# A change to a kernel

A Trainium2 kernel in Tile. Each change is traced through the code before it is run; then its result is given, and at the end why.

## The inputs

From the reference program:

~~~python
D_MODEL = 1024
BATCH = 1
SEQ = 512
DEPTH = 1
DEC_BATCH = 8
DEC_SEQ = 4
PAST_LEN = 1024
PAGE_SIZE = 128
SSM_HEADS = 8
SSM_HEAD_DIM = 64
D_SSM = SSM_HEADS * SSM_HEAD_DIM
SSM_GROUPS = 2
D_STATE = 64
CONV_W = 4
CONV_DIM = D_SSM + 2 * SSM_GROUPS * D_STATE
SSD_CHUNK = 128
NSA_HEADS = 8
NSA_KV_HEADS = 2
HEAD_DIM = 64
D_NSA = NSA_HEADS * HEAD_DIM
KV_DIM = NSA_KV_HEADS * HEAD_DIM
N_KV_PROJ = 6
CMP_STRIDE = 16
CMP_BLOCK = 2 * CMP_STRIDE
CMP_HIDDEN = 128
SEL_BLOCK = 64
SEL_TOP_N = 16
WINDOW = 512
Q_BLOCK = 64
N_BRANCH = 3
ROPE_THETA = 10000.0
D_FF = 2816
D_MIX = D_SSM + D_NSA
IN_SPLITS = (D_SSM, CONV_DIM, SSM_HEADS, D_NSA, N_KV_PROJ * KV_DIM, NSA_HEADS * N_BRANCH)
IN_OFFSETS = tuple(int(v) for v in np.cumsum(IN_SPLITS)[:-1])
D_IN = sum(IN_SPLITS)
ALPHA = (2.0 * DEPTH) ** 0.25
BETA = (8.0 * DEPTH) ** -0.25
LN_EPS = 1e-5
RMS_EPS = 1e-5
NEG_INF = -1e30
kernel_name = "hymba_ssd_nsa_macaron_deepnorm_step"
~~~

The reference program's inputs, by name, type and shape:

~~~text
x_prompt: float32 [1, 512, 1024]
x_sample: float32 [8, 4, 1024]
cache_k_cmp: float32 [1, 80, 128, 2, 64]
cache_v_cmp: float32 [1, 80, 128, 2, 64]
cache_k_slc: float32 [1, 80, 128, 2, 64]
cache_v_slc: float32 [1, 80, 128, 2, 64]
cache_k_win: float32 [1, 8, 512, 2, 64]
cache_v_win: float32 [1, 8, 512, 2, 64]
state_ssm: float32 [1, 8, 8, 64, 64]
state_conv: float32 [1, 8, 3, 768]
page_table: int32 [8, 8]
w_in: float32 [1, 1024, 2592]
b_gate: float32 [1, 24]
conv_w: float32 [1, 4, 768]
conv_b: float32 [1, 768]
dt_bias: float32 [1, 8]
a_log: float32 [1, 8]
d_skip: float32 [1, 8]
ssm_norm_w: float32 [1, 512]
cmp_k_w1: float32 [1, 32, 64, 128]
cmp_k_w2: float32 [1, 128, 64]
cmp_k_pe: float32 [1, 32, 64]
cmp_v_w1: float32 [1, 32, 64, 128]
cmp_v_w2: float32 [1, 128, 64]
cmp_v_pe: float32 [1, 32, 64]
w_out: float32 [1, 1024, 1024]
ln1_g: float32 [1, 1024]
ln1_b: float32 [1, 1024]
ln2_g: float32 [1, 1024]
ln2_b: float32 [1, 1024]
ln3_g: float32 [1, 1024]
ln3_b: float32 [1, 1024]
ffn1_w_gate: float32 [1, 1024, 2816]
ffn1_w_up: float32 [1, 1024, 2816]
ffn1_w_down: float32 [1, 2816, 1024]
ffn2_w_gate: float32 [1, 1024, 2816]
ffn2_w_up: float32 [1, 1024, 2816]
ffn2_w_down: float32 [1, 2816, 1024]
~~~

## The kernel

This version passes the check below. Parts that the changes do not touch are left out, as marked.

~~~python
import math
from contextlib import ExitStack
from itertools import chain
import numpy as np
import concourse.bass as bass
import concourse.tile as tile
from concourse import mybir
from concourse._compat import with_exitstack
import concourse._compat as _compat
def _warn_once_fixed(msg, *args, **kwargs):
    kwargs.pop("level", None)
_compat.warn_once_per_call_stack = _warn_once_fixed
# ... lines 13 to 15 left out
except Exception:
    pass
# ... lines 18 to 25 left out
HT = HP + HS
# ... lines 27 to 32 left out
GELU_C = math.sqrt(2.0 / math.pi)
def _consts():
# ... lines 35 to 38 left out
    c["triu"] = (p[:, None] <= p[None, :])
# ... lines 40 to 42 left out
    same = tok[:, None] // 4 == tok[None, :] // 4
# ... lines 44 to 60 left out
    sel = np.zeros((128, 2, 128))
    for qd in range(2):
        sel[qd * 16 + b_of * 4 + t_of, qd, p] = 1.0
    c["sel"] = sel.reshape(128, 256)
    hh = g_of * 4 + p % 4
    c["hm"] = np.repeat(hh[:, None] == np.arange(8)[None, :], 3, 1)
# ... lines 67 to 71 left out
    for qd in range(2):
        for t in range(4):
            s = qd * 16 + b_of * 4 + t
            cum[s, qd, p] = (t <= l32) & (g8 < 2)
# ... lines 76 to 97 left out
P_COLS = [("g1", 8), ("b1", 8), ("g2", 8), ("b2", 8), ("g3", 8), ("b3", 8), ("cw", 24), ("cb", 6),
# ... lines 99 to 113 left out
class Weights:
    def __init__(self, nc, pool, units, dma):
        self.nc, self.pool, self.units, self.dma, self.n = nc, pool, units, dma, 0
    def get(self, eng=None):
        nc, ap = self.nc, self.units[self.n]
        self.n += 1
        _, nk, m = ap.shape
# ... lines 121 to 128 left out
def step_kernel(ctx, tc, I, O, stop=99):
    nc = tc.nc
    MUL, ADD, SUB, MAX = OP.mult, OP.add, OP.subtract, OP.max
    PS = bass.MemoryType.PSUM
# ... lines 133 to 183 left out
    def gemm(ps, wt, rhs, nk, k0=0, start=True, stop=True, m=128):
        hi, lo = wt
        rh, rl = rhs
        for k in range(nk):
            b = start and k == 0
            e = stop and k == nk - 1
            nc.tensor.matmul(ps, hi[:, k, :m], rh(k0 + k), start=b, stop=False)
            nc.tensor.matmul(ps, hi[:, k, :m], rl(k0 + k), start=False, stop=False)
            nc.tensor.matmul(ps, lo[:, k, :m], rh(k0 + k), start=False, stop=e)
# ... lines 193 to 199 left out
    class Norm:
        def __init__(self, pool, g, b, n, eps, to_x=True):
            self.g, self.b, self.eps, self.to_x = g, b, eps, to_x
            self.n = n
            self.m0 = pool.tile([128, 2, HT], F32, name="ln_m0")
            self.accS = keep.tile([128, 2, HT], F32, name=f"accS{n}", tag="accS")
            self.accQ = keep.tile([128, 2, HT], F32, name=f"accQ{n}", tag="accQ")
            self.y = []
# ... lines 208 to 214 stand in the diff
            last = d == KD - 1
            q = pool.tile([128, 2, HT], F32, name="ln_q", bufs=2)
            if h.start == 0:
                if self.to_x:
                    new_x(d)
                else:
                    self.y.append(keep.tile([128, 2, HT], F32, name=f"y{d}", tag=f"XH{d}"))
            eng = nc.vector if last else nc.gpsimd
            nc.vector.tensor_tensor(s[:, h], s[:, h], self.m0[:, h], op=SUB)
            nc.scalar.activation(q[:, h], s[:, h], AF.Square)
            if self.to_x:
                nc.scalar.activation(XH[d][:, h, :HT], s[:, h], AF.Identity, scale=self.g[:, d:d + 1])
                nc.vector.scalar_tensor_tensor(XL[d][:, h, :HT], s[:, h], self.g[:, d:d + 1],
                                               f32(XH[d])[:, h, :HT], op0=MUL, op1=SUB)
            else:
                nc.vector.tensor_scalar(self.y[d][:, h], s[:, h], self.g[:, d:d + 1], None, op0=MUL)
            for acc, v in ((self.accS, s), (self.accQ, q)):
                if d == 0:
                    nc.vector.tensor_copy(acc[:, h], v[:, h])
                else:
                    eng.tensor_tensor(acc[:, h], v[:, h], acc[:, h], op=ADD)
            if self.to_x and h.start == 0:
                for j, col in enumerate((self.g, self.b)):
                    o = (slice(None), 0, slice(HT + j, HT + j + 1))
                    nc.scalar.activation(XH[d][o], col[:, d:d + 1], AF.Copy)
                    nc.vector.tensor_tensor(XL[d][o], col[:, d:d + 1], f32(XH[d])[o], op=SUB)
        def stats(self, pool, psum, halves=(0, 1), tag="st"):
            if 0 in halves:
# ... lines 243 to 253 stand in the diff
                nc.vector.scalar_tensor_tensor(v[:, 0], pq[:, :HT], 1.0 / D, mq[:, 1], op0=MUL, op1=SUB)
                nc.vector.tensor_scalar(v[:, 0], v[:, 0], 0.0, None, op0=MAX)
                nc.scalar.activation(v[:, 1], v[:, 0], AF.Sqrt, bias=self.eps)
                nc.vector.reciprocal(self.rstd[:, h], v[:, 1])
                nc.vector.scalar_tensor_tensor(self.nmr[:, h], mq[:, 0], -1.0, self.rstd[:, h], op0=MUL, op1=MUL)
        def fold(self, ps, h, cw, out, pool):
            m = cw.shape[0]
            if h == 0:
                nc.vector.tensor_copy(cw, ps[:m, HT:HT + 2])
            t = pool.tile([128, HT], F32, name="fold_t", bufs=2)
            nc.vector.tensor_tensor(t[:m], ps[:m, :HT], self.rstd[:m, h], op=MUL)
# ... lines 265 to 271 left out
    def ffn(pre, post, last):
        with tc.tile_pool(name="ffn", bufs=1) as fp, tc.tile_pool(name="ffn_ps", bufs=1, space=PS) as pp:
            hH = fp.tile([128, KF, 2, HT], F32R, name="hH")
            hL = fp.tile([128, KF, 2, HT], F32R, name="hL")
            with tc.tile_pool(name="ffn_g", bufs=1) as gp:
                for f in range(KF):
                    sg = {}
                    for which in range(2):
                        wt = W.get()
                        cw = gp.tile([128, 2], F32, name="cw", bufs=4)
                        for h in range(2):
                            ps = pp.tile([128, 512], F32, name="mm", bufs=4)
                            rh, rl, n = xcols(h, pre is not None)
                            gemm(ps[:, :n], wt, (rh, rl), KD)
                            if f == 0 and which == 0 and h == 0 and pre is not None:
                                pre.stats(gp, pp)
                            if pre is None:
                                src = ps[:, :HT]
                            else:
                                src = gp.tile([128, HT], F32, name="fold_o", bufs=2)
                                pre.fold(ps, h, cw, src, gp)
                            if which == 0:
                                sg[h] = gp.tile([128, HT], F32, name="sg", bufs=3)
                                if pre is None:
                                    nc.scalar.activation(sg[h], src, AF.Silu)
                                else:
                                    nc.scalar.activation(sg[h], src, AF.Silu, bias=cw[:, 1:2])
                            else:
                                hf = gp.tile([128, HT], F32, name="hf", bufs=2)
                                if pre is None:
                                    nc.vector.tensor_tensor(hf, src, sg[h], op=MUL)
                                else:
                                    nc.vector.scalar_tensor_tensor(hf, src, cw[:, 1:2], sg[h], op0=ADD, op1=MUL)
                                split(hH[:, f, h], hL[:, f, h], hf)
            with tc.tile_pool(name="ffn_d", bufs=1) as dp:
                nrm = Norm(dp, *post, eps4, to_x=not last)
                for d in range(KD):
# ... lines 309 to 313 left out
                    ps = [pp.tile([128, 512], F32, name="mm", bufs=4) for _ in range(2)]
                    wts = [W.get() for _ in range(3)]
                    def down(i, h):
                        gemm(ps[h][:, :HT], wts[i], (lambda k: hH[:, k, h], lambda k: hL[:, k, h]),
                             min(8, KF - 8 * i), 8 * i, start=i == 0, stop=i == 2)
                    def residual(h):
                        nc.vector.scalar_tensor_tensor(t[:, h], t[:, h], 2.0 * ALPHA, ps[h][:, :HT],
                                                       op0=MUL, op1=ADD)
                    if d < KD - 1:
# ... lines 323 to 327 left out
                        if d == 0:
                            nrm.mean0(t, dp, pp)
# ... lines 330 to 353 left out
    n1 = ffn(None, (pcol("g1"), pcol("b1"), 1), False)
# ... lines 355 to 363 left out
    def gelu2(x, pool, n):
        p = x.shape[0]
        a = pool.tile([128, n], F32, name="ge_a", bufs=1)
        nc.scalar.activation(a[:p], x, AF.Square)
        nc.vector.tensor_scalar(a[:p], a[:p], 0.044715, 1.0, op0=MUL, op1=ADD)
        nc.vector.tensor_tensor(a[:p], a[:p], x, op=MUL)
# ... lines 370 to 376 stand in the diff
            for j, (gen, k) in enumerate(parts):
# ... lines 378 to 393 stand in the diff
            S.dta = mp.tile([128, 5, 8], F32, name="dta")
            S.qbd = mp.tile([128, 2, 4, 32], F32, name="qbd")
            S.newk = mp.tile([128, 2, 2, HS], F32, name="newk")
            S.vcat = mp.tile([128, 2, 2, HS], F32, name="vcat")
            S.peb = mp.tile([128, 2], F32, name="peb")
            S.zero = mp.tile([128, 1], F32, name="zero")
            S.kcT = mp.tile([128, 8, 64], F32, name="kcT")
            S.vcS = mp.tile([128, 4, 128], F32, name="vcS")
            S.triu = mp.tile([128, 128], F32, name="triu")
            nc.vector.memset(S.zero, 0.0)
# ... lines 404 to 409 stand in the diff
            cst(vrf[:, 8:9], "sub16")
            nc.vector.tensor_copy(vrf[:, 0:8], S.vrow)
# ... lines 412 to 417 stand in the diff
                S.KcH = ap.tile([128, 2, 32], F32R, name="KcH")
                S.KcL = ap.tile([128, 2, 32], F32R, name="KcL")
                S.V = ap.tile([128, 2, 4, 2, 64], F32, name="V")
                S.Vc = ap.tile([32, 2, 64], F32, name="Vc")
# ... lines 422 to 427 left out
                cst(S.anyc, "anyc")
                nc.vector.tensor_copy(S.idb, ident)
                with ExitStack() as e:
                    gp = pool(e, "mixa")
# ... lines 432 to 444 stand in the diff
            S.z = xp_.tile([128, 4, 2, HT], F32, name="z")
            with ExitStack() as e:
                gp = pool(e, "mixe", side="right")
# ... lines 448 to 454 stand in the diff
            with ExitStack() as e:
                gp = pool(e, "mixf")
                n2 = Norm(gp, pcol("g2"), pcol("b2"), 2, eps1)
                mH = [gp.tile([128, 2, HT], F32R, name=f"mH{k}") for k in range(8)]
                mL = [gp.tile([128, 2, HT], F32R, name=f"mL{k}") for k in range(8)]
                for h in range(2):
                    for k in range(8):
# ... lines 462 to 466 left out
                        else:
                            split(hi, lo, S.om[:, k - 4, h])
                for d in range(KD):
                    t = S.pages.tile([128, 2, HT], F32, name="res0", tag="pg", bufs=6)
                    n1.value(d, t, gp, nc.gpsimd if d % 2 else nc.vector)
# ... lines 472 to 484 stand in the diff
    def proj(n1, gp, pp, out=None, m=128, tag="sc", bufs=3, lo=nc.gpsimd):
        wt = W.get(lo)
        if out is None:
            t = gp.tile([128, 2, HT], F32, name="pj_u", bufs=2)
# ... lines 489 to 495 left out
        for h in range(2):
            ps = pp.tile([128, 512], F32, name="pj", tag=tag, bufs=bufs)
            rh, rl, n = xcols(h, True)
            gemm(ps[:m, :n], wt, (rh, rl), KD, m=m)
            if not n1.extra_done:
                n1.extra_done = True
                n1.stats(gp, pp, tag="tp")
            if h == 0:
                nc.vector.tensor_copy(cw[:m], ps[:m, HT:HT + 2])
                nc.gpsimd.tensor_scalar(base[:m], n1.nmr[:m], cw[:m, 0:1], cw[:m, 1:2], op0=MUL, op1=ADD)
            nc.vector.tensor_tensor(t[:m, h], ps[:m, :HT], n1.rstd[:m, h], op=MUL)
# ... lines 507 to 509 left out
    def proj_kvq(n1, S, gp, pp):
# ... lines 511 to 519 left out
        for name in ("kc", "vc", "q0", "q1", "q2", "q3", "ks", "kw", "vs", "vw"):
            t = IN_TILES.index(name)
            u = proj(n1, gp, pp, lo=nc.vector if name == "kc" else nc.gpsimd)
# ... lines 523 to 548 left out
            elif name in ("vs", "vw"):
                br = int(name == "vw")
                nc.vector.tensor_copy(S.vcat[:, :, br], v[:, :, HP:])
                pt = pp.tile([128, 4, 2, 64], F32, name="tp", bufs=2)
# ... lines 553 to 555 left out
            else:
# ... lines 557 to 571 left out
                if i == 3:
                    proj_gates(n1, S, gp, pp)
    def compress_prompt(S, cT, gp, pp):
        w2 = pcol("w2")
        for kv in range(2):
# ... lines 577 to 579 left out
            ps = pp.tile([128, 2, 128], F32, name="mm", bufs=2)
            for half in range(2):
                gemm(ps[:, half, :66], W.get(nc.gpsimd), (lambda s: cH[:, s], lambda s: cL[:, s]), 8)
# ... lines 583 to 585 left out
            nc.vector.tensor_copy(t, ps[:, 0, 64:66])
            nc.vector.tensor_tensor(S.peb[:, kv:kv + 1], t[:, 0:1], ps[:, 1, 65:66], op=ADD)
            x = gp.tile([128, 2, 32], F32, name="cp_x", bufs=2)
            nc.scalar.activation(x, ps[:, 0, :64].rearrange("p (g n) -> p g n", g=2), AF.Identity,
                                 bias=S.peb[:, kv:kv + 1])
            nc.vector.tensor_tensor(x[:, :, :31], x[:, :, :31],
                                    ps[:, 1, :64].rearrange("p (g n) -> p g n", g=2)[:, :, 1:], op=ADD)
            ge = gelu2(x.rearrange("p g n -> p (g n)"), gp, 64)
            po = pp.tile([128, 512], F32, name="tp", bufs=2)
# ... lines 595 to 612 left out
    def proj_gates(n1, S, gp, pp):
        dgT = proj(n1, gp, pp, m=32)
        dg = gp.tile([128, 5, 32], F32, name="dg")
        nc.gpsimd.memset(dg, 0.0)
        pt = pp.tile([128, 5, 32], F32, name="tp", bufs=2)
# ... lines 618 to 626 left out
        nc.vector.tensor_tensor(e, dg[:, :, 8:32], bg[:, None, :].to_broadcast([128, 5, 24]), op=ADD)
        nc.scalar.activation(e, e, AF.Exp, scale=-1.0)
        nc.vector.tensor_scalar(e, e, 1.0, None, op0=ADD)
        nc.vector.reciprocal(S.G, e)
# ... lines 631 to 634 left out
        nc.vector.tensor_tensor(x, dg[:, :, 0:8], pcol("dtb")[:, None, :].to_broadcast([128, 5, 8]), op=ADD)
# ... lines 636 to 649 left out
        nc.vector.tensor_tensor(S.dt, x, c, op=ADD)
# ... lines 651 to 653 left out
        nc.vector.tensor_tensor(S.dta, S.dt, al[:, None, :].to_broadcast([128, 5, 8]), op=MUL)
    def proj_x(n1, S, gp, pp):
        stc = gp.tile([128, 6, 24], F32, name="stc")
        nc.sync.dma_start(stc, I["stc"])
        half = gp.tile([128, 30], F32, name="cv_half")
        nc.vector.tensor_scalar(half[:, :24], pcol("cw"), 0.5, None, op0=MUL)
        nc.vector.tensor_scalar(half[:, 24:], pcol("cb"), 0.5, None, op0=MUL)
        for i in range(6):
            hp_ = gp.tile([128, 3 + 512], F32, name="hist_p", tag="e", bufs=3)
            hs = gp.tile([128, 8, 7], F32, name="hist_s", bufs=2)
            nc.vector.memset(hp_[:, 0:3], 0.0)
            nc.vector.tensor_copy(hs[:, :, 0:3], stc[:, i].rearrange("p (b k) -> p b k", k=3))
            us = gp.tile([128, 2, HS], F32, name="hist_u", bufs=2)
            proj(n1, gp, pp, ((hp_[:, 3:].rearrange("p (h c) -> p h c", h=2), slice(0, HP)),
                              (us, slice(HP, HT))), tag="mm", bufs=2)
            nc.vector.tensor_copy(hs[:, :, 3:], us.rearrange("p h (b t) -> p (h b) t", t=4))
            nc.sync.dma_start(O["pconv"][:, i], hp_[:, 512:])
            nc.sync.dma_start(O["sconv"][:, i], hs[:, :, 4:])
            accs = ((S.xs[:, i], lambda k: hp_[:, k:k + 512]),
                    (S.xq[:, i].rearrange("p (b t) -> p b t", t=4), lambda k: hs[:, :, k:k + 4]))
            e = gp.tile([128, 2, HT], F32, name="si_e", bufs=1).rearrange("p a b -> p (a b)")
            for (acc, src), n in zip(accs, (512, 32)):
                w = [half[:, i * 4 + k:i * 4 + k + 1] for k in range(4)]
                nc.scalar.activation(acc, src(0), AF.Identity, scale=w[0], bias=half[:, 24 + i:25 + i])
                taps = (1, 2, 3)
                if n == 512:
                    taps = (2, 3)
                    nc.scalar.activation(e[:, :n], src(1), AF.Copy, scale=w[1])
                    padd(acc, acc, e[:, :n])
                for k in taps:
                    nc.vector.scalar_tensor_tensor(acc, src(k), w[k], acc, op0=MUL, op1=ADD)
            e = gp.tile([128, 2, HT], F32, name="si_e", bufs=1).rearrange("p a b -> p (a b)")
            for acc, n in ((S.xs[:, i], 512), (S.xq[:, i], 32)):
                nc.scalar.activation(e[:, :n], acc, AF.Tanh)
                nc.vector.scalar_tensor_tensor(acc, e[:, :n], 1.0, acc, op0=ADD, op1=MUL)
            yield
    def proj_z(n1, S, gp, pp, i):
        z = S.z[:, i]
        proj(n1, gp, pp, ((z, slice(0, HT)),), tag="mm", bufs=2)
# ... lines 693 to 695 left out
    def attend_prompt(S, gp, pp):
        def bank():
            return pp.tile([128, 512], F32, name="sc", bufs=3)
        def turn():
            return pp.tile([128, 512], F32, name="tp", bufs=2)
        def compressed(qt):
            s = bank()[:, 0:256].rearrange("p (h c) -> p h c", h=8)
            nc.tensor.matmul(s, S.idb, S.mk[:, qt][:, None, :].to_broadcast([128, 8, 32]), start=True, stop=False)
# ... lines 704 to 710 left out
            nc.vector.tensor_tensor(p, s, m[:, :, None].to_broadcast([128, 8, 32]), op=SUB)
# ... lines 712 to 714 left out
            nc.vector.tensor_tensor(m, m, S.G[:, qt].rearrange("p (h b) -> p h b", b=3)[:, :, 0], op=MUL)
            if qt == 0:
                nc.vector.tensor_scalar(m, m, S.anyc[:, 0:1], None, op0=MUL)
            pmul(p, p, m[:, :, None].to_broadcast([128, 8, 32]))
            return p
        def probs(qt, h, br):
# ... lines 721 to 735 left out
            nc.vector.tensor_tensor(m[:, 1:2], m[:, 1:2], S.G[:, qt, h * 3 + 1 + br:h * 3 + 2 + br], op=MUL)
            nc.gpsimd.tensor_scalar(p, p, m[:, 1:2], S.zero, op0=MUL, op1=ADD)
            return p
        for qt in range(4):
            pc = compressed(qt)
            n = qt + 1
            for hp in range(4):
                g = hp // 2
                if hp % 2 == 0:
                    pv = pp.tile([128, 4, 128], F32, name="pv", bufs=1)
# ... lines 746 to 750 left out
                def outs(v, t, start=False, stop=False):
                    for hh in range(2):
                        nc.tensor.matmul(pv[hh * 64:hh * 64 + 64, hp % 2], v, t[:, hh], start=start, stop=stop)
# ... lines 754 to 764 left out
                if hp % 2:
                    o = S.om[:, hp - 1:hp + 1, qt // 2, (qt % 2) * 128:(qt % 2) * 128 + 128]
                    nc.scalar.activation(o, pv[:, 0:2], AF.Copy)
                yield
    def ssd(n1, S, gp, pp):
        chunks = ssd_prompt(S, gp, pp)
        yield from ssd_sample(S, gp, pp)
        for c in range(4):
            yield next(chunks)
            proj_z(n1, S, gp, pp, c)
# ... lines 775 to 778 left out
    def ssd_prompt(S, gp, pp):
# ... lines 780 to 783 left out
        ec = None
        for c in range(4):
            xc = S.xs[:, :, c * 128:c * 128 + 128]
            td = gp.tile([128, 8, 128], F32, name="td")
            dc = S.dta[:, c]
# ... lines 789 to 801 stand in the diff
            nc.scalar.activation(bt, pt[:, :128], AF.Copy)
            tail = gp.tile([128, 8], F32, name="tail")
            nc.scalar.activation(tail, pt[:, 128:136], AF.Exp)
# ... lines 805 to 824 stand in the diff
                ec = gp.tile([128, 4, 128], F32, name="ecs", tag="e", bufs=3)
# ... lines 826 to 832 stand in the diff
                nc.tensor.matmul(o, xdt[:, h], w[:, h], start=True, stop=c == 0)
# ... lines 834 to 840 stand in the diff
            if c == 0:
                nc.vector.tensor_copy(state, up)
            else:
                nc.vector.tensor_tensor(state, state, ec[:, :, 127:128].to_broadcast([128, 4, 64]), op=MUL)
                nc.vector.tensor_tensor(state, state, up, op=ADD)
            t = xc[:, 0:4]
            pmul(t, t, dsk[:, :, None].to_broadcast([128, 4, 128]))
            for g in range(2):
                nc.vector.tensor_tensor(t[:, g * 2:g * 2 + 2], t[:, g * 2:g * 2 + 2], y[g], op=ADD)
            yield
        nc.sync.dma_start(O["pssm"], state)
    def ssd_sample(S, gp, pp):
        dsk = pcol("dsk")
        triS = gp.tile([32, 32], F32, name="triS")
        ltS = gp.tile([32, 32], F32, name="ltS")
        oneB = gp.tile([32, 8], F32, name="oneB")
        cumr = gp.tile([32, 256], F32, name="cumr")
        gm = gp.tile([128, 8], F32, name="gm")
        rep = gp.tile([8, 128], F32, name="rep")
        hsel = gp.tile([8, 4], F32, name="hsel")
        for t_, k, rows in ((triS, "triuS", 32), (ltS, "ltS", 32), (oneB, "oneB", 32), (cumr, "cumr", 32),
                            (gm, "gm", 128), (rep, "rep", 8), (hsel, "hsel", 8)):
# ... lines 863 to 875 stand in the diff
        for qd in range(2):
            nc.tensor.matmul(pt[:, 144 + 8 * qd:152 + 8 * qd], cumr[:, qd * 128:qd * 128 + 128], dds,
                             start=True, stop=True)
        bs = gp.tile([32, 2, 64], F32, name="bs")
        nc.vector.tensor_copy(bs, pt[:32, :128].rearrange("p (g n) -> p g n", g=2))
# ... lines 881 to 886 left out
        nc.vector.tensor_tensor(er.rearrange("p q g r -> p q (g r)"), er.rearrange("p q g r -> p q (g r)"),
                                gm[:, None, :].to_broadcast([128, 2, 8]), op=MUL)
        sc = gp.tile([128, 2, 4], F32, name="sc_s")
        nc.vector.tensor_tensor(sc, er[:, :, 0], er[:, :, 1], op=ADD)
        xt = gp.tile([32, 8, 64], F32, name="xt_s", tag="xt")
# ... lines 892 to 912 stand in the diff
        ys = gp.tile([128, 4, 32], F32, name="ys")
        pmul(ys, xq[:, 0:4], dsk[:, :, None].to_broadcast([128, 4, 32]))
        nc.vector.tensor_tensor(ys, ys, y[:, :, :32], op=ADD)
        cbd = gp.tile([128, 8, 32], F32, name="cbd")
        nc.gpsimd.memset(cbd, 0.0)
        for g in range(2):
# ... lines 919 to 934 stand in the diff
                for g in range(2):
                    src = pt[:, rh * 128:rh * 128 + 128].rearrange("p (b x) -> p b x", b=4)[:, :, g * 4:g * 4 + 4]
                    o = ys[:, g * 2 + rh, qd * 16:qd * 16 + 16].rearrange("p (b l) -> p b l", l=4)
                    nc.vector.tensor_tensor(o, o, src, op=ADD)
        nc.vector.tensor_copy(S.xq[:, 0:4], ys)
# ... lines 940 to 946 stand in the diff
        for gr in range(4):
            if gr % 2 == 0:
# ... lines 949 to 957 stand in the diff
            nc.sync.dma_start(O["sssm"][:, gr], h0b)
            yield
    def ssd_norm(S, h, gp, pp):
        zp, zs = S.z[:, :, h, :HP], S.z[:, :, h, HP:]
        nc.vector.tensor_tensor(zp, zp, S.xs[:, 0:4, h * HP:h * HP + HP], op=MUL)
        nc.vector.tensor_tensor(zs, zs, S.xq[:, 0:4, h * HS:h * HS + HS], op=MUL)
        sq = gp.tile([128, 4, HT], F32, name="rm_q", tag="td", bufs=1)
# ... lines 965 to 971 stand in the diff
        nc.vector.tensor_tensor(S.z[:, :, h], S.z[:, :, h], sm[:, None, :].to_broadcast([128, 4, HT]), op=MUL)
    last_page = []
    def page_group(S, src, b):
        with ExitStack() as e:
            if len(last_page) > 8:
                e.enter_context(tc.issue_after(last_page[-5]))
            _, at = nc.values_load_multi_w_load_instructions(
                ptab[0:1, b * 8:b * 8 + 8], engines=(mybir.EngineType.SP,), min_val=0, max_val=NPAGE - 1,
                skip_runtime_bounds_check_because="the table holds numbers of the pool's pages")
        t = S.pages.tile([128, 8, 128], F32, name="pg", bufs=6)
# ... lines 982 to 985 left out
    def compress_sample(S, gp, pp):
        w2 = pcol("w2")
        for kv in range(2):
            wts = [W.get() for half in range(2)]
            for pr in range(4):
# ... lines 991 to 998 left out
                ps = pp.tile([128, 2, 2, 2, 64], F32, name="mm", bufs=2)
                for half in range(2):
                    def cols(t):
                        return lambda s: t[:, :, s].rearrange("p i g n -> p g i n")
                    gemm(ps[:, half].rearrange("p g b n -> p (g b n)"), wts[half], (cols(cH), cols(cL)), 8)
                x = gp.tile([128, 2, 2, 64], F32, name="cs_x", bufs=1)
                nc.scalar.activation(x, ps[:, 0], AF.Identity, bias=S.peb[:, kv:kv + 1])
                nc.vector.tensor_tensor(x[:, :, :, :63], x[:, :, :, :63], ps[:, 1, :, :, 1:], op=ADD)
                ge = gelu2(x.rearrange("p g b n -> p (g b n)"), gp, 256)
                po = pp.tile([128, 512], F32, name="tp", bufs=2)
# ... lines 1009 to 1017 left out
        S.ahead = [page_group(S, I["kslc"], b) for b in range(4)]
    def attend_sample(S, gp, pp):
        cn = {}
        for k, w, rows in (("mnew", 4, 128), ("mwin", 4, 128), ("sel", 256, 32), ("hm", 24, 128), ("bdm", 4, 128),
                           ("jidx", 16, 128), ("bo4", 128, 128)):
# ... lines 1023 to 1045 stand in the diff
                for br in range(2):
                    nc.tensor.matmul(pt[r, 64 + 4 * br:68 + 4 * br], q, S.newk[:, qd, br, b * 4:b * 4 + 4],
                                     start=True, stop=True)
            sn = gp.tile([128, 72], F32, name="as_sn", bufs=2)
            nc.vector.tensor_copy(sn, pt[:, :72])
            p = gp.tile([128, 1028 + 516], F32, name="as_p", bufs=1)
            ps = scores()
            kw = [window("kwin", pr) for pr in range(2)]
            for b in range(4):
                r, q, _ = rows(b)
                nc.tensor.matmul(ps[r], q, kw[b // 2][:, b % 2], start=True, stop=True)
            nc.scalar.activation(p[:, 1028:1540], ps, AF.Copy)
            nc.vector.tensor_tensor(p[:, 1028:1032], p[:, 1028:1032], cn["mwin"], op=ADD)
            nc.vector.tensor_tensor(p[:, 1540:1544], sn[:, 68:72], cn["mnew"], op=ADD)
            yield
            sc = [scores() for part in range(2)]
            for b in range(4):
                r, q, bb = rows(b)
                kt = S.ahead[bb] if bb < 4 else page_group(S, I["kslc"], bb)
                for part in range(2):
                    nc.tensor.matmul(sc[part][r], q, kt[:, part * 4:part * 4 + 4], start=True, stop=True)
            yield
            m = gp.tile([128, 3], F32, name="as_m", bufs=2)
            sm = gp.tile([128, 3], F32, name="as_s", bufs=2)
            pc = gp.tile([128, 2, 64], F32, name="as_pc", bufs=2)
            nc.gpsimd.memset(pc, 0.0)
            nc.vector.reduce_max(m[:, 0:1], sn[:, 0:63], axis=AX.X, negate=True)
            nc.scalar.activation(pc[:, 0, 0:63], sn[:, 0:63], AF.Exp, bias=m[:, 0:1],
# ... lines 1074 to 1080 stand in the diff
            im = gp.tile([128, 16], F32, name="as_im", bufs=2)
            nc.vector.tensor_reduce(im, ic.rearrange("p (j k) -> p j k", k=4), axis=AX.X, op=ADD)
            nc.vector.tensor_tensor(im[:, 1:16], im[:, 1:16], ic[:, 3:63:4], op=ADD)
            mn = gp.tile([128, 2], F32, name="as_mn", bufs=2)
            nc.vector.tensor_reduce(mn[:, 0:1], im[:, 1:15], axis=AX.X, op=OP.min)
            cd = gp.tile([128, 16], F32, name="as_cd", bufs=2)
            nc.vector.tensor_scalar(cd[:, 1:15], im[:, 1:15], mn[:, 0:1], None, op0=OP.is_equal)
            nc.vector.tensor_tensor(cd[:, 1:15], cd[:, 1:15], cn["jidx"][:, 1:15], op=MUL)
            nc.vector.tensor_reduce(mn[:, 1:2], cd[:, 1:15], axis=AX.X, op=MAX)
            nc.vector.tensor_scalar(cd, cn["jidx"], mn[:, 1:2], NEG, op0=OP.is_equal, op1=MUL)
            for part in range(2):
                j = slice(part * 8, part * 8 + 8)
                nc.vector.tensor_tensor(p[:, :1024].rearrange("p (t j s) -> p j s t", j=16, s=8)[:, j],
                                        sc[part].rearrange("p (j s t) -> p j s t", j=8, s=8),
                                        cd[:, j, None, None].to_broadcast([128, 8, 8, 8]), op=ADD)
            nc.vector.tensor_tensor(p[:, 1024:1028], sn[:, 64:68], cn["mnew"], op=ADD)
# ... lines 1097 to 1111 left out
            for br, a in enumerate((1024, 1540)):
                nc.vector.tensor_tensor(pn[:, br], cn["bdm"][:, :, None].to_broadcast([128, 4, 4]),
                                        p[:, a:a + 4][:, None, :].to_broadcast([128, 4, 4]), op=MUL)
            yield
            T = gp.tile([128, 14, 128], F32, name="as_T", bufs=1)
            srcs = [p[:, i * 128:i * 128 + 128] for i in range(8)]
            srcs += [p[:, 1028 + i * 128:1028 + i * 128 + 128] for i in range(4)]
# ... lines 1119 to 1125 stand in the diff
                if a < 12:
                    (nc.scalar.copy if a % 8 else nc.vector.tensor_copy)(T[:, a:a + n], pt[:, :n])
# ... lines 1128 to 1139 stand in the diff
                vt = S.pages.tile([128, 8, 128], F32, name="pg", bufs=6)
                nc.gpsimd.indirect_dma_start(
                    out=vt.rearrange("p a b -> p (a b)"), out_offset=None, in_=I["vslc"],
                    in_offset=bass.IndirectOffsetOnAxis(ap=S.vrow[:, bb:bb + 1], axis=0))
                if b % 2 == 0:
                    vw = window("vwin", b // 2)
                for i in range(8):
                    nc.tensor.matmul(oc[r], T[:, i, r], vt[:, i], start=False, stop=False)
                for i in range(4):
                    nc.tensor.matmul(oc[r], T[:, 8 + i, r], vw[:, b % 2, i * 128:i * 128 + 128], start=False, stop=False)
                k = slice((bb % 2) * 64, (bb % 2) * 64 + 63)
# ... lines 1151 to 1157 stand in the diff
                src = pt[g * 64:g * 64 + 64, 0].rearrange("p (b g t r) -> p b g t r", b=4, g=2, t=4)[:, :, g, :, r]
                dst = S.om[(h % 2) * 64:(h % 2) * 64 + 64, h // 2, qd, HP:].rearrange("p (b t) -> p b t", t=4)
                (nc.scalar.copy if h % 2 else nc.vector.tensor_copy)(dst, src)
            yield
    n2 = mix(n1)
    if stop <= 2:
        return
    ffn(n2, (pcol("g3"), pcol("b3"), 3), True)
# ... lines 1166 to 1171 left out
def _layout(x):
# ... lines 1173 to 1189 left out
    par = dict(cw=x["conv_w"][0].reshape(4, 6, 128).transpose(2, 1, 0).reshape(128, 24), cb=_cols(x["conv_b"][0]),
# ... lines 1191 to 1196 left out
    o["par"] = np.concatenate([par[k] for k, _ in P_COLS], 1)
# ... lines 1198 to 1206 left out
    o["h0a"] = h0.transpose(1, 5, 0, 2, 3, 4).reshape(128, 8, 256)
    o["h0b"] = h0.transpose(3, 4, 1, 2, 0, 5).reshape(128, 4, 8, 64)
# ... lines 1209 to 1214 left out
def _unlay(o):
# ... lines 1216 to 1231 left out
    pm = o["pssm"].reshape(2, 64, 4, 64).transpose(0, 2, 3, 1)
    out.append(pm.reshape(1, 1, 8, 64, 64))
# ... lines 1234 to 1243 left out
    I = {k: nc.dram_tensor(f"in_{k}", a.shape, mybir.dt.from_np(a.dtype), kind="ExternalInput").ap()
         for k, a in arrays.items()}
# ... lines 1246 to 1250 left out
~~~

## The check

Each version is built for the chip and then run in the instruction-level simulator with its race detector on. The run must end, and the outputs must be finite and agree with the reference within bounds. A version can fail by a data race, a semaphore race, a deadlock, NaN or inf, wrong values, a read of memory that it has not written, or a refusal by the build. The simulator fills memory that was never written with NaN and refuses most reads of bytes that still belong to an earlier tile. Tile gives a tile its slot at its first write; tiles of one tag take their slots in the order in which the code first writes them, while other ready work may be reordered; a deadlock over slots is found when the kernel is built.

## Change 1, to the kernel above

~~~diff
--- before.py
+++ after.py
@@ -208,7 +208,7 @@
             self.extra_done = False
         def mean0(self, s, pool, psum, tag="st"):
             for h in range(2):
-                pm = psum.tile([128, 512], F32, name="ln_ps", tag=tag, bufs=2 if tag == "tp" else 1)
+                pm = psum.tile([128, 512], F32, name="ln_ps", tag=tag, bufs=1 if tag == "st" else 2)
                 nc.tensor.matmul(pm[:, :HT], ones, s[:, h], start=True, stop=True)
                 nc.scalar.activation(self.m0[:, h], pm[:, :HT], AF.Copy, scale=1.0 / 128)
         def tile(self, d, s, pool, h=slice(0, 2)):
@@ -243,11 +243,11 @@
                 self.rstd = keep.tile([128, 2, HT], F32, name=f"rstd{self.n}", tag="rstd")
                 self.nmr = keep.tile([128, 2, HT], F32, name=f"nmr{self.n}", tag="nmr")
             for h in halves:
-                pm = psum.tile([128, 512], F32, name="ln_ps", tag=tag, bufs=2 if tag == "tp" else 1)
+                pm = psum.tile([128, 512], F32, name="ln_ps", tag=tag, bufs=1 if tag == "st" else 2)
                 nc.tensor.matmul(pm[:, :HT], ones, self.accS[:, h], start=True, stop=True)
                 mq = pool.tile([128, 2, HT], F32, name="ln_mq", bufs=1)
                 nc.scalar.activation(mq[:, 0], pm[:, :HT], AF.Copy, scale=1.0 / D)
-                pq = psum.tile([128, 512], F32, name="ln_ps2", tag=tag, bufs=2 if tag == "tp" else 1)
+                pq = psum.tile([128, 512], F32, name="ln_ps2", tag=tag, bufs=1 if tag == "st" else 2)
                 nc.tensor.matmul(pq[:, :HT], ones, self.accQ[:, h], start=True, stop=True)
                 v = pool.tile([128, 2, HT], F32, name="ln_v", bufs=1)
                 nc.vector.tensor_tensor(mq[:, 1], mq[:, 0], mq[:, 0], op=MUL)
@@ -370,7 +370,7 @@
         nc.scalar.activation(a[:p], a[:p], AF.Tanh, scale=GELU_C)
         nc.vector.scalar_tensor_tensor(a[:p], a[:p], 1.0, x, op0=ADD, op1=MUL)
         return a
-    def weave(*parts):
+    def weave(*parts, finish=True):
         n = max(k for _, k in parts)
         done = [0] * len(parts)
         for i in range(n):
@@ -378,16 +378,16 @@
                 while done[j] * n < (i + 1) * k:
                     next(gen, None)
                     done[j] += 1
-        for gen, _ in parts:
-            for _ in gen:
-                pass
+        if finish:
+            for gen, _ in parts:
+                for _ in gen:
+                    pass
     def mix(n1):
         class S:
             pass
         def pool(es, name, **kw):
             return es.enter_context(tc.tile_pool(name=name, bufs=1, **kw))
         with ExitStack() as es:
-            pp = pool(es, "mix_ps", space=PS)
             mp = pool(es, "mix")
             S.G = mp.tile([128, 5, 24], F32, name="G")
             S.dt = mp.tile([128, 5, 8], F32, name="dt")
@@ -404,6 +404,7 @@
             nc.gpsimd.memset(S.qbd, 0.0)
             cst(S.triu, "triu")
             S.pages = pool(es, "pages")
+            om_ = pool(es, "mix_o")
             S.vrow = mp.tile([128, 8], I32, name="vrow")
             vrf = mp.tile([128, 9], F32, name="vrf")
             nc.gpsimd.dma_start(S.vrow, I["ptabv"])
@@ -412,6 +413,7 @@
             nc.vector.tensor_scalar(vrf[:, 0:8], vrf[:, 0:8], 16.0, vrf[:, 8:9], op0=MUL, op1=ADD)
             nc.vector.tensor_copy(S.vrow, vrf[:, 0:8])
             with ExitStack() as ea:
+                pp = pool(ea, "mix_ps", space=PS)
                 ap = pool(ea, "att", side="right")
                 S.QS = ap.tile([128, 8, 512], F32R, name="QS")
                 S.K = ap.tile([128, 2, 2, 2, 512], F32R, name="K")
@@ -432,13 +434,13 @@
                     proj_kvq(n1, S, gp, pp)
                 if stop <= 1.2:
                     return
-                op_ = pool(es, "mix_o")
-                S.om = op_.tile([128, 4, 2, HT], F32, name="om")
+                S.om = om_.tile([128, 4, 2, HT], F32, name="om")
                 with ExitStack() as e:
                     gp = pool(e, "mixb")
                     weave((attend_prompt(S, gp, pp), 16), (compress_sample(S, gp, pp), 4))
                 if stop <= 1.3:
                     return
+            pp = pool(es, "mix_ps2", space=PS)
             xp_ = pool(es, "mix_x")
             S.xs = xp_.tile([128, 6, 512], F32, name="xs")
             S.xq = xp_.tile([128, 6, 32], F32, name="xq")
@@ -448,7 +450,7 @@
                 att = attend_sample(S, gp, pp)
                 with ExitStack() as e2:
                     gp2 = pool(e2, "mixc")
-                    weave((proj_x(n1, S, gp2, pp), 6), (att, 5))
+                    weave((proj_x(n1, S, gp2, pp), 7), (att, 5), finish=False)
                     weave((ssd(n1, S, gp2, pp), 10), (att, 7))
             if stop <= 1.5:
                 return
@@ -472,13 +474,13 @@
                     wt = W.get()
                     s = gp.tile([128, 2, HT], F32, name="res", bufs=2)
                     for h in range(2):
-                        ps = pp.tile([128, 512], F32, name="mm", tag="sc", bufs=3)
+                        ps = pp.tile([128, 512], F32, name="mm", tag=("mm", "as")[h], bufs=2)
                         gemm(ps[:, :HT], wt, (lambda k: mH[k][:, h], lambda k: mL[k][:, h]), KD)
                         nc.vector.scalar_tensor_tensor(s[:, h], t[:, h], ALPHA, ps[:, :HT], op0=MUL, op1=ADD)
                         if d == KD - 1:
                             n2.tile(d, s, gp, slice(h, h + 1))
                     if d == 0:
-                        n2.mean0(s, gp, pp, "tp")
+                        n2.mean0(s, gp, pp, "sd")
                     if d < KD - 1:
                         n2.tile(d, s, gp)
         return n2
@@ -789,13 +791,13 @@
             for h in range(8):
                 eng = nc.gpsimd if h % 2 else nc.vector
                 eng.tensor_scalar(td[:, h], S.triu, dc[:, h:h + 1], S.zero, op0=MUL, op1=ADD)
-            pt = pp.tile([128, 512], F32, name="tp", bufs=2)
+            pt = pp.tile([128, 512], F32, name="sd", bufs=2)
             for i in range(4):
                 nc.tensor.transpose(pt[:, i * 128:i * 128 + 128], xc[:, i], ident)
             xdt = gp.tile([128, 8, 64], F32, name="xdt")
             nc.vector.tensor_tensor(xdt, pt.rearrange("p (h d) -> p h d", h=8),
                                     S.dt[:, c][:, :, None].to_broadcast([128, 8, 64]), op=MUL)
-            pt = pp.tile([128, 512], F32, name="tp", bufs=2)
+            pt = pp.tile([128, 512], F32, name="sd", bufs=2)
             nc.tensor.transpose(pt[:, :128], xc[:, 4], ident)
             nc.tensor.matmul(pt[:, 128:136], lt, dc, start=True, stop=True)
             bt = gp.tile([128, 128], F32, name="bt")
@@ -805,20 +807,20 @@
             xt = gp.tile([128, 8, 64], F32, name="xt")
             pmul(xt, xdt, tail[:, :, None].to_broadcast([128, 8, 64]))
             cbm = gp.tile([128, 2, 128], F32, name="cbm")
+            cb = (pt[:, 256:384], pp.tile([128, 512], F32, name="cb", tag="mm", bufs=2)[:, :128])
             for g in range(2):
-                cb = pp.tile([128, 512], F32, name="cb", tag="pv", bufs=1)[:, :128]
                 r = slice(g * 64, g * 64 + 64)
-                nc.tensor.matmul(cb, xc[r, 4], xc[r, 5], start=True, stop=True)
-                nc.vector.tensor_tensor(cbm[:, g], cb, S.triu, op=MUL)
+                nc.tensor.matmul(cb[g], xc[r, 4], xc[r, 5], start=True, stop=True)
+                nc.vector.tensor_tensor(cbm[:, g], cb[g], S.triu, op=MUL)
             w = gp.tile([128, 8, 128], F32, name="wdec")
             for a in range(2):
-                sg = pp.tile([128, 4, 128], F32, name="sg", tag="tp", bufs=2)
+                sg = pp.tile([128, 4, 128], F32, name="sg", tag="sd", bufs=2)
                 nc.tensor.matmul(sg, lt, td[:, a * 4:a * 4 + 4], start=True, stop=True)
                 nc.scalar.activation(w[:, a * 4:a * 4 + 4], sg, AF.Exp)
                 nc.vector.tensor_tensor(w[:, a * 4:a * 4 + 4], w[:, a * 4:a * 4 + 4],
                                         cbm[:, a:a + 1].to_broadcast([128, 4, 128]), op=MUL)
             if c > 0:
-                pe_ = pp.tile([128, 4, 128], F32, name="tp", bufs=2)
+                pe_ = pp.tile([128, 4, 128], F32, name="sd", bufs=2)
                 for g in range(2):
                     nc.tensor.matmul(pe_[g * 64:g * 64 + 64], ones[:, :64], td[:, g * 4:g * 4 + 4],
                                      start=True, stop=True)
@@ -826,7 +828,7 @@
                 nc.scalar.activation(ec, pe_, AF.Exp)
                 cs = gp.tile([128, 4, 128], F32, name="cs", tag="e", bufs=3)
                 pmul(cs, ec, xc[:, 5][:, None, :].to_broadcast([128, 4, 128]))
-            y = [pp.tile([128, 2, 128], F32, name="y", tag="sc", bufs=3) for _ in range(2)]
+            y = [pp.tile([128, 2, 128], F32, name="y", bufs=2) for _ in range(2)]
             for h in range(8):
                 g = h // 4
                 o = y[g][(h % 2) * 64:(h % 2) * 64 + 64, (h % 4) // 2]
@@ -834,7 +836,7 @@
                 if c > 0:
                     r = slice(g * 64, g * 64 + 64)
                     nc.tensor.matmul(o, state[r, h % 4], cs[r, h % 4], start=False, stop=True)
-            up = pp.tile([128, 512], F32, name="up", tag="pv", bufs=1)[:, :256].rearrange("p (a b) -> p a b", a=4)
+            up = pp.tile([128, 512], F32, name="up", tag="sd", bufs=2)[:, :256].rearrange("p (a b) -> p a b", a=4)
             for g in range(2):
                 nc.tensor.matmul(up[g * 64:g * 64 + 64], bt[:, g * 64:g * 64 + 64], xt[:, g * 4:g * 4 + 4],
                                  start=True, stop=True)
@@ -863,13 +865,13 @@
             cst(t_, k, rows=rows)
         xq = S.xq
         ds_, dds = S.dt[:32, 4], S.dta[:32, 4]
-        pt = pp.tile([128, 512], F32, name="tp", bufs=2)
+        pt = pp.tile([128, 512], F32, name="sd", bufs=2)
         for i in range(4):
             nc.tensor.transpose(pt[:32, i * 128:i * 128 + 128], xq[:, i], ident)
         xd = gp.tile([32, 8, 64], F32, name="xd_s", tag="xdt")
         nc.vector.tensor_tensor(xd, pt[:32].rearrange("p (h d) -> p h d", h=8),
                                 ds_[:, :, None].to_broadcast([32, 8, 64]), op=MUL)
-        pt = pp.tile([128, 512], F32, name="tp", bufs=2)
+        pt = pp.tile([128, 512], F32, name="sd", bufs=2)
         nc.tensor.transpose(pt[:32, :128], xq[:, 4], ident)
         nc.tensor.matmul(pt[:32, 128:136], ltS, dds, start=True, stop=True)
         nc.tensor.matmul(pt[:8, 136:144], dds, oneB, start=True, stop=True)
@@ -892,21 +894,21 @@
         pmul(xt, xd, tl[:, :, None].to_broadcast([32, 8, 64]))
         tds = gp.tile([32, 8, 32], F32, name="td_s", tag="td")
         pmul(tds, triS[:, None, :].to_broadcast([32, 8, 32]), dds[:, :, None].to_broadcast([32, 8, 32]))
-        sg = pp.tile([128, 4, 128], F32, name="sg", tag="tp", bufs=2)
+        sg = pp.tile([128, 4, 128], F32, name="sg", tag="sd", bufs=2)
         sgs = sg[:32].rearrange("p a b -> p (a b)")[:, 0:256]
         nc.tensor.matmul(sgs, ltS, tds, start=True, stop=True)
         cbm = gp.tile([32, 2, 32], F32, name="cbm_s")
+        cb = (pt[:32, 256:288], sg[:32, 2, :32])
         for g in range(2):
-            cb = pp.tile([128, 512], F32, name="cb", tag="pv", bufs=1)[:, :128]
             r = slice(g * 64, g * 64 + 64)
-            nc.tensor.matmul(cb[:32, :32], xq[r, 4], xq[r, 5], start=True, stop=True)
-            nc.vector.tensor_tensor(cbm[:, g], cb[:32, :32], triS, op=MUL)
+            nc.tensor.matmul(cb[g], xq[r, 4], xq[r, 5], start=True, stop=True)
+            nc.vector.tensor_tensor(cbm[:, g], cb[g], triS, op=MUL)
         ws = gp.tile([32, 8, 32], F32, name="w_s", tag="wdec")
         nc.scalar.activation(ws.rearrange("p a b -> p (a b)"), sgs, AF.Exp)
         for g in range(2):
             nc.vector.tensor_tensor(ws[:, g * 4:g * 4 + 4], ws[:, g * 4:g * 4 + 4],
                                     cbm[:, g:g + 1].to_broadcast([32, 4, 32]), op=MUL)
-        y = pp.tile([128, 4, 128], F32, name="y", tag="sc", bufs=3)
+        y = pp.tile([128, 4, 128], F32, name="y", bufs=2)
         for h in range(8):
             nc.tensor.matmul(y[(h % 2) * 64:(h % 2) * 64 + 64, h // 2, :32], xd[:, h], ws[:, h],
                              start=True, stop=True)
@@ -919,16 +921,16 @@
             r = slice(g * 64, g * 64 + 64)
             nc.vector.tensor_copy(cbd[r, :, g * 4:g * 4 + 4], xq[r, 5].rearrange("p (b l) -> p b l", l=4))
         for qd in range(2):
-            h0a = S.pages.tile([128, 4, 256], F32, name="h0a", tag="pg", bufs=6)
+            h0a = gp.tile([128, 4, 256], F32, name="h0a", bufs=2)
             nc.sync.dma_start(h0a, I["h0a"][:, qd * 4:qd * 4 + 4])
-            yi = pp.tile([128, 4, 128], F32, name="y", tag="sc", bufs=3)
+            yi = pp.tile([128, 4, 128], F32, name="y", bufs=2)
             for b in range(4):
                 nc.tensor.matmul(yi[b * 32:b * 32 + 32, 0:2], cbd[:, qd * 4 + b], h0a[:, b],
                                  start=True, stop=True)
             yis = gp.tile([128, 4, 64], F32, name="yis", bufs=1)
             nc.vector.tensor_tensor(yis, yi[:, 0:2].rearrange("p a (b d) -> p (a b) d", b=2),
                                     sc[:, qd][:, :, None].to_broadcast([128, 4, 64]), op=MUL)
-            pt = pp.tile([128, 512], F32, name="tp", bufs=2)
+            pt = pp.tile([128, 512], F32, name="sd", bufs=2)
             for rh in range(2):
                 nc.tensor.transpose(pt[:, rh * 128:rh * 128 + 128], yis[:, rh * 2:rh * 2 + 2], ident)
             for rh in range(2):
@@ -940,7 +942,7 @@
         mx = gp.tile([8, 4, 8], F32, name="mx")
         nc.vector.tensor_tensor(mx, hsel[:, :, None].to_broadcast([8, 4, 8]),
                                 ee[:, None, :].to_broadcast([8, 4, 8]), op=MUL)
-        pt = pp.tile([128, 512], F32, name="tp", bufs=2)
+        pt = pp.tile([128, 512], F32, name="sd", bufs=2)
         nc.tensor.matmul(pt[:, :32], rep, mx.rearrange("p a b -> p (a b)"), start=True, stop=True)
         ex = gp.tile([128, 4, 8], F32, name="ex")
         nc.scalar.activation(ex.rearrange("p a b -> p (a b)"), pt[:, :32], AF.Copy)
@@ -949,9 +951,9 @@
                 bx = gp.tile([32, 8, 64], F32, name="bx", tag="xdt")
                 nc.vector.tensor_tensor(bx, oneB[:, :, None].to_broadcast([32, 8, 64]),
                                         bs[:, gr // 2][:, None, :].to_broadcast([32, 8, 64]), op=MUL)
-            u_ = pp.tile([128, 4, 128], F32, name="y", tag="sc", bufs=3)
+            u_ = pp.tile([128, 4, 128], F32, name="sd", bufs=2)
             nc.tensor.matmul(u_, xt[:, gr * 2:gr * 2 + 2], bx, start=True, stop=True)
-            h0b = S.pages.tile([128, 8, 64], F32, name="h0b", tag="pg", bufs=6)
+            h0b = gp.tile([128, 8, 64], F32, name="h0b", bufs=2)
             nc.sync.dma_start(h0b, I["h0b"][:, gr])
             pmul(h0b, h0b, ex[:, gr][:, :, None].to_broadcast([128, 8, 64]))
             nc.vector.tensor_tensor(h0b, h0b, u_.rearrange("p a (b n) -> p (a b) n", b=2), op=ADD)
@@ -965,7 +967,7 @@
         nc.scalar.activation(sq, S.z[:, :, h], AF.Square)
         sm = gp.tile([128, HT], F32, name="rm_s", bufs=1)
         nc.vector.tensor_reduce(sm, sq.rearrange("p i c -> p c i"), axis=AX.X, op=ADD)
-        pm = pp.tile([128, 512], F32, name="tp", bufs=2)
+        pm = pp.tile([128, 512], F32, name="sd", bufs=2)
         nc.tensor.matmul(pm[:, :HT], ones, sm, start=True, stop=True)
         nc.scalar.activation(sm, pm[:, :HT], AF.Sqrt, scale=1.0 / 512, bias=eps4)
         nc.vector.reciprocal(sm, sm)
@@ -1023,23 +1025,22 @@
             cn[k] = gp.tile([rows, w], F32, name="c_" + k)
             cst(cn[k], k, rows=rows)
         for qd in range(2):
-            pt = pp.tile([128, 512], F32, name="tp", bufs=2)
-            nc.tensor.matmul(pt[:, :24], cn["sel"][:, qd * 128:qd * 128 + 128], S.G[:32, 4], start=True, stop=True)
+            pt = pp.tile([128, 512], F32, name="sn", tag="as", bufs=2)
+            nc.tensor.matmul(pt[:, 72:96], cn["sel"][:, qd * 128:qd * 128 + 128], S.G[:32, 4], start=True, stop=True)
             gt = gp.tile([128, 24], F32, name="as_gt", bufs=2)
-            nc.vector.tensor_tensor(gt, pt[:, :24], cn["hm"], op=MUL)
+            nc.vector.tensor_tensor(gt, pt[:, 72:96], cn["hm"], op=MUL)
             gr = gp.tile([128, 3], F32, name="as_gr", bufs=2)
             nc.vector.tensor_reduce(gr, gt.rearrange("p (h b) -> p b h", b=3), axis=AX.X, op=ADD)
             def rows(b):
                 return slice(b * 32, b * 32 + 32), S.qbd[:, qd, b], qd * 4 + b
             def scores():
-                return pp.tile([128, 512], F32, name="sc", bufs=3)
+                return pp.tile([128, 512], F32, name="as", bufs=2)
             def window(k, pr):
                 t = S.pages.tile([128, 2, 512], F32, name="win", tag="pg", bufs=6)
                 o = slice(qd * 4 + pr * 2, qd * 4 + pr * 2 + 2)
                 nc.sync.dma_start(t, I[k][:, o])
                 nc.scalar.dma_start(O[k][:, o], t)
                 return t
-            pt = pp.tile([128, 512], F32, name="sn", tag="pv", bufs=1)
             for b in range(4):
                 r, q, bb = rows(b)
                 nc.tensor.matmul(pt[r, 0:64], q, S.kcT[:, bb], start=True, stop=True)
@@ -1074,7 +1075,7 @@
                                  accum_out=sm[:, 0:1])
             nc.vector.reciprocal(sm[:, 0:1], sm[:, 0:1])
             nc.vector.tensor_scalar(pc[:, 0], pc[:, 0], sm[:, 0:1], None, op0=MUL)
-            pi = pp.tile([128, 512], F32, name="tp", bufs=2)
+            pi = pp.tile([128, 512], F32, name="pi", tag="sd", bufs=2)
             nc.tensor.matmul(pi[:, :64], cn["bo4"], pc[:, 0], start=True, stop=True)
             ic = gp.tile([128, 64], F32, name="as_ic", bufs=2)
             nc.vector.tensor_copy(ic, pi[:, :64])
@@ -1119,7 +1120,7 @@
             srcs += [pc.rearrange("p a b -> p (a b)"), pn.rearrange("p a b c -> p (a b c)")]
             for a in range(0, 14, 4):
                 n = min(4, 14 - a)
-                pt = pp.tile([128, 4, 128], F32, name="tp", bufs=2)
+                pt = pp.tile([128, 4, 128], F32, name="as", bufs=2)
                 for j in range(n):
                     w = srcs[a + j].shape[1]
                     nc.tensor.transpose(pt[:w, j], srcs[a + j], ident)
@@ -1128,12 +1129,12 @@
                 else:
                     nc.vector.tensor_copy(T[:, 12], pt[:, 0])
                     nc.vector.tensor_copy(T[:32, 13], pt[:32, 1])
-            pt = pp.tile([128, 4, 128], F32, name="tp", bufs=2)
+            pt = pp.tile([128, 4, 128], F32, name="as", bufs=2)
             nc.tensor.transpose(pt[:32, 0], S.vcat[:, qd].rearrange("p a b -> p (a b)"), ident)
             vn = gp.tile([32, 128], F32, name="as_vn", bufs=2)
             nc.vector.tensor_copy(vn, pt[:32, 0])
             yield
-            oc = pp.tile([128, 512], F32, name="o", tag="pv", bufs=1)[:, 0:128]
+            oc = pp.tile([128, 512], F32, name="o", tag="as", bufs=2)[:, 0:128]
             nc.tensor.matmul(oc, T[:32, 13], vn, start=True, stop=False)
             for b in range(4):
                 r, _, bb = rows(b)
@@ -1151,7 +1152,7 @@
                 nc.tensor.matmul(oc[r], T[k, 12, r], S.vcS[k, bb // 2], start=False, stop=True)
             os_ = gp.tile([128, 128], F32, name="as_o", bufs=2)
             nc.vector.tensor_copy(os_, oc)
-            pt = pp.tile([128, 4, 128], F32, name="tp", bufs=2)
+            pt = pp.tile([128, 4, 128], F32, name="as", bufs=2)
             nc.tensor.transpose(pt[:, 0], os_, ident)
             for h in range(8):
                 g, r = h // 4, h % 4
~~~

### Trace

1. Inventory of the diff.
 - `mean0`, `stats`: bufs becomes 1 for "st", otherwise 2.
 - `weave`: gains `finish`.
 - `mix`: PSUM pool `mix_ps` now lives inside `ea`. `mix_ps2` opens afterwards. `mix_o` opens earlier.
 - First late weave: `proj_x` count is 7, with `finish=False`.
 - Output projection: tags "mm" and "as". `mean0` uses "sd".
 - `ssd_prompt`: tiles move to "sd" and "y". `cb` becomes a pair, `pt[:, 256:384]` and an "mm" tile.
 - `ssd_sample`: "sd" and "y". `cb` becomes `(pt[:32, 256:288], sg[:32, 2, :32])`. `h0a` and `h0b` move to `gp`.
 - `ssd_norm`: "sd".
 - `attend_sample`: gate sums share the `sn` tile at columns 72:96. Everything is on "as" except `pi`, on "sd".

2. Do the PSUM banks fit? The first pool has "sc" 3, "tp" 2, "pv" 1 and "mm" 2, so 8 banks. The second has "mm" 2, "as" 2, "sd" 2 and "y" 2, so 8 banks. `mix_ps` closes with `ea` before `mix_ps2` opens. `n1.stats(gp, pp, tag="tp")` runs at the first `proj`, in the first pool, with bufs 2. `mean0(..., "sd")` gets bufs 2, as the other "sd" tiles do. `ffn` passes "st", giving 1. The tags agree.

3. Does `finish=False` lose work? With n = 7, `proj_x` gets one `next` per trip. Six reach its yields and the seventh runs the tail past the last one. `att` gets 5 steps: on trip i it advances while `done * 7 < (i + 1) * 5`, so trip 0 gives 1 and trip 6 ends at 5. The second weave steps `att` seven times and then drains it, since `finish` is True. No instruction is dropped. `S.xs` is complete before `ssd`.

4. Can "as" slots deadlock? Per `qd`: `pt`, `ps`, then `sc[0]` and `sc[1]`. `pt` is read by `gt` and by the `sn` copy before `sc[0]` is written, and `ps` by the Copy into `p[:, 1028:1540]`. Both `sc` tiles are read into `p` before the transposes. `oc` then holds one slot, and the final `pt` comes after `os_` has been copied from `oc`. Only `attend_sample` uses "as" during the weave. Every wait points to an earlier read.

5. Can "sd" or "y" deadlock? Prompt chunk: `pt`, `pt`, `sg`, `sg`, `pe_`, `up`. The first `sg` needs the first `pt`, read by `xdt`. The second `sg` needs the second `pt`, whose last reader is the `cbm[:, 0]` product, already written. `y[0]` and `y[1]` fill the two "y" slots and are read before the chunk's yield. In the sample path `y` is added to `ys` before `yi` recycles its slot. `pi` is copied to `ic` at once. This closes.

6. Is the sharing of `sn` legal? Columns 72:96 are written by the `sel` matmul and read by `gt`. Columns 0:72 are written by later matmuls and read by `sn`. No accumulation group is open when another start flag clears bits. Tile orders the VectorE read against PE writes of the bank. Data and written bits hold.

7. Pages and space. `h0a` costs 4 * 256 * 4 = 4096 bytes, twice, and `h0b` 2048 bytes, twice: 12288 bytes in `mixc`. `mix_o` costs 4 * 2 * 272 * 4 = 8704 bytes and is present during `mixa` too. The other tiles of these pools are partly omitted, so no total can be formed. `S.om` keeps its first write after `mixa`.

8. Who writes one bank from which row tile? In the prompt, `cb[0]` has K = 64 on partitions 0:64 in `pt`'s bank. That bank's earlier writes (transpose of `xc[:, 4]`, `lt` matmul) have K = 128 and occupy the same rows. `cb[1]`, rows 64:128, goes to a separate "mm" bank. The two row tiles are apart here.

9. The same question for the sample path. `pt` gets transposes with K = 128, then `ltS`, `dds` and `cumr` with K = 32 at partition 0, then `cb[0]` on rows 0:64. All contain row group 0.
 `sg` gets `nc.tensor.matmul(sgs, ltS, tds, ...)`: K = 32, partitions 0:32, output partitions 0:32, columns 0:256. It then gets `cb[1] = sg[:32, 2, :32]`, from `xq[64:128, 4]` and `xq[64:128, 5]`: K = 64 in rows 64:128, output partitions 0:32, columns 256:288. Bytes 0:1024 and 1024:1152 are disjoint, but bank and quadrant are the same.

10. Does anything order those two PE writes? The Trainium skill's PSUM page says that different row tiles may not access one bank at the same time and that software must synchronise them; such writes into one bank × quadrant raise the collision. Tile gives two TensorE instructions queue order only, which is not enough across row tiles. The only reader of `sgs`, `nc.scalar.activation(ws..., sgs, AF.Exp)`, is written after both `cb` matmuls, so no evacuation lies between. Formerly `cb` had its own "pv" bank.

11. Does `cb[0]` between them serve as the order? It uses rows 0:64, so it overlaps `sgs` in the array, but not `cb[1]` on rows 64:128. The TensorE page lets matmuls of distinct row groups run concurrently, about 4 ns apart. It gives monotone starts and ends, not a gap between the streams. In addition, `cb[0]` does not depend on `tds`, which `pmul` produces, so `cb[0]` may be placed before `sgs`, leaving `sgs` and `cb[1]` adjacent. The suspicion stays open.

12. Does another path show the same shape? `oc` goes from `T[:32, 13]` (rows 0:32) to `T[k, 12, r]` at rows 64:127 when `bb` is odd, but twelve K = 128 matmuls, overlapping both, stand between. `y[g]` in the prompt keeps one row half per bank. Only the `sg` pair of step 9 lacks a separator.

13. Weighing. Tags, slots, weave counts and written data hold. Space and omitted lines are not shown to fail. The one fault that survives is the pair of row tiles in `sg`'s bank, with no semaphore between them. Its doubt is whether the intervening `cb[0]` keeps them apart in the simulated run. The forecast is a PSUM bank conflict in `ssd_sample`, with moderate confidence.

Verdict before the run: it fails with a data race (chance of passing: 42 in 100).

### Result

The version passed the check.

## Why change 1 passed

A near version failed with a data race:

~~~text
PsumBankConflict: PSUM bank conflict (core 0): PE WRITE(sg_8775) and the earlier PE WRITE(sg_8775) both use PSUM bank 5, partitions 0-31, and nothing orders them: the earlier instruction is PE instruction #5320 and engine PE is only synchronized with PE instructions through #5312. PSUM collision: two Tensor Engine matmuls from different row tiles (stationary operands at SBUF partitions 0 and 64, tiling mode 64x32) write the same PSUM bank quadrant (partitions 0-31 and 0-31) without ordering. The PE array runs different row tiles of one tiling mode concurrently; on trn2 this is NRT error 1004 (PSUM_COLLISION) at 4 or more fp32 columns per matmul and silently wrong sums at 1-2 columns.
[cut]
~~~

From that version to this one (the hunks that bear on the fault; 6 others are left out):

~~~diff
--- before.py
+++ after.py
@@ -808,9 +808,9 @@
             pmul(xt, xdt, tail[:, :, None].to_broadcast([128, 8, 64]))
             cbm = gp.tile([128, 2, 128], F32, name="cbm")
-            cb = pt[:, 256:512].rearrange("p (g l) -> p g l", g=2)
+            cb = (pt[:, 256:384], pp.tile([128, 512], F32, name="cb", tag="mm", bufs=2)[:, :128])
             for g in range(2):
                 r = slice(g * 64, g * 64 + 64)
-                nc.tensor.matmul(cb[:, g], xc[r, 4], xc[r, 5], start=True, stop=True)
-            nc.vector.tensor_tensor(cbm, cb, S.triu[:, None, :].to_broadcast([128, 2, 128]), op=MUL)
+                nc.tensor.matmul(cb[g], xc[r, 4], xc[r, 5], start=True, stop=True)
+                nc.vector.tensor_tensor(cbm[:, g], cb[g], S.triu, op=MUL)
             w = gp.tile([128, 8, 128], F32, name="wdec")
             for a in range(2):
@@ -829,8 +829,8 @@
                 cs = gp.tile([128, 4, 128], F32, name="cs", tag="e", bufs=3)
                 pmul(cs, ec, xc[:, 5][:, None, :].to_broadcast([128, 4, 128]))
-            y = pp.tile([128, 2, 2, 128], F32, name="y", bufs=1)
+            y = [pp.tile([128, 2, 128], F32, name="y", bufs=2) for _ in range(2)]
             for h in range(8):
                 g = h // 4
-                o = y[(h % 2) * 64:(h % 2) * 64 + 64, g, (h % 4) // 2]
+                o = y[g][(h % 2) * 64:(h % 2) * 64 + 64, (h % 4) // 2]
                 nc.tensor.matmul(o, xdt[:, h], w[:, h], start=True, stop=c == 0)
                 if c > 0:
@@ -898,9 +899,9 @@
         nc.tensor.matmul(sgs, ltS, tds, start=True, stop=True)
         cbm = gp.tile([32, 2, 32], F32, name="cbm_s")
-        cb = sg[:32, 2:4, :32]
+        cb = (pt[:32, 256:288], sg[:32, 2, :32])
         for g in range(2):
             r = slice(g * 64, g * 64 + 64)
-            nc.tensor.matmul(cb[:, g], xq[r, 4], xq[r, 5], start=True, stop=True)
-        nc.vector.tensor_tensor(cbm, cb, triS[:, None, :].to_broadcast([32, 2, 32]), op=MUL)
+            nc.tensor.matmul(cb[g], xq[r, 4], xq[r, 5], start=True, stop=True)
+            nc.vector.tensor_tensor(cbm[:, g], cb[g], triS, op=MUL)
         ws = gp.tile([32, 8, 32], F32, name="w_s", tag="wdec")
         nc.scalar.activation(ws.rearrange("p a b -> p (a b)"), sgs, AF.Exp)
~~~

The place most likely to break is the sample path's pair of `cb` matmuls. Their stationary operand `xq[r, 4]` has 64 rows, starting at partition 0 for g = 0 and 64 for g = 1. With 32 output partitions they are two row tiles of one mode, 64x32.

The near version put both in `cb = sg[:32, 2:4, :32]`: one bank, partitions 0-31, independent matmuls. Its message names exactly that: both writes to `sg_8775`, operands at partitions 0 and 64, mode 64x32. Now `cb = (pt[:32, 256:288], sg[:32, 2, :32])` gives each row tile its own bank.

The write `sgs` still shares a bank and quadrant with `cb[1]`, but `ltS` has 32 rows and 32 columns, so it runs in mode 32x32. The message and the Trainium skill's PSUM page both limit the measured collision to row tiles of one tiling mode. That rule decides the case.

The prompt got the same care: `cb[1]` moved to an "mm" tile, and `y[g]` keeps the `state[r, h % 4]` matmuls of one g in one bank. The near version's `y` held both. Whether those two places would have failed is not run, since the message names only `sg`.

The trace in hindsight. Steps 10 and 11 went wrong. Step 10 took any two row tiles in one bank and quadrant as the hazard and dropped the words "of one tiling mode" that the Trainium skill attaches to the measured collision. Step 11 then argued over whether `cb[0]` separates `sgs` from `cb[1]`, without working out the modes. The shapes were printed: `ltS` is [32, 32], so 32x32; `xq[r, 4]` is 64 rows by 32 columns, so 64x32. The skill's page also quotes a broader vendor sentence with no mode in it, so how a chip treats mixed modes is not run.

Step 12 closed `oc` by the matmuls in between. A firmer closure is printed: each `oc[r]` takes its own 32-partition quadrant per b, so the `T[k, 12, r]` matmuls at rows 0 and 64 never write the same one. `T[:32, 13]` does write all four quadrants, but it has 32 rows and 128 columns, so it is in another mode than `T[k, 12, r]` with its 63 rows and 32 columns. Step 8 rightly saw the two prompt tiles apart. The counts in steps 2, 3, 7 and 9 hold.

To carry over. When small matmuls are packed into a shared PSUM bank, write down row start, rows and columns of each stationary operand, and look for two different row tiles of the same tiling mode in one bank and quadrant with nothing ordering them.
